# A change to a kernel

A Trainium2 kernel in raw Bass. Each change is traced through the code before it is run; then its result is given, and at the end why.

## The inputs

From the reference program:

~~~python
D_MODEL = 1024
BATCH = 1
SEQ = 1024
DEPTH = 1
CHUNK = 64
Q_BLOCK = 128
HEAD_DIM = 64
A_HEADS = 4
A_VDIM = 2 * HEAD_DIM
B_HEADS = 8
B_LEFT_CHUNKS = 8
B_BAND = (B_LEFT_CHUNKS + 1) * CHUNK
B_REL_CLIP = 128
C_HEADS = 8
T5_BUCKETS = 32
T5_MAX_DIST = 2048
N_BRANCH = 3
A_QK_W = A_HEADS * 2 * HEAD_DIM
A_V_W = A_HEADS * A_VDIM
B_W = B_HEADS * HEAD_DIM
C_W = C_HEADS * HEAD_DIM
IN_WIDTH = 2 * A_QK_W + A_V_W + 3 * B_W + 3 * C_W + C_HEADS + N_BRANCH * D_MODEL
D_FF = -(-8 * D_MODEL // (3 * 256)) * 256
RMS_EPS = 1e-6
NEG_INF = -1e30
kernel_name = "hybrid_gated_diff_band_forget_block"
_drawn_inputs = setup_inputs
def setup_inputs(seed: int = 0) -> dict:
    key = jax.random.key(seed)
    ks = jax.random.split(key, 20)
    f32 = jnp.float32
    nrm = lambda k, shape, s: jax.random.normal(k, shape, f32) * s
    return {
        "x": nrm(ks[0], (BATCH, SEQ, D_MODEL), 1.0),
        "norm_mix_g": 1.0 + nrm(ks[1], (DEPTH, D_MODEL), 0.05),
        "w_in": nrm(ks[2], (DEPTH, D_MODEL, IN_WIDTH), D_MODEL ** -0.5),
        "b_forget": jax.random.uniform(ks[3], (DEPTH, C_HEADS), f32, 2.0, 6.0),
        "diff_lambda": nrm(ks[4], (DEPTH, 4, HEAD_DIM), 0.1),
        "diff_subln_g": 1.0 + nrm(ks[5], (DEPTH, A_VDIM), 0.05),
        "t5_table": nrm(ks[6], (T5_BUCKETS, A_HEADS), 0.5),
        "b_rel_table": nrm(ks[7], (DEPTH, B_REL_CLIP + CHUNK, B_HEADS), 0.5),
        "w_br_a": nrm(ks[8], (DEPTH, A_V_W, D_MODEL), A_V_W ** -0.5),
        "w_br_b": nrm(ks[9], (DEPTH, B_W, D_MODEL), B_W ** -0.5),
        "w_br_c": nrm(ks[10], (DEPTH, C_W, D_MODEL), C_W ** -0.5),
        "w_out": nrm(ks[11], (DEPTH, D_MODEL, D_MODEL), D_MODEL ** -0.5),
        "norm_ffn_g": 1.0 + nrm(ks[12], (DEPTH, D_MODEL), 0.05),
        "w_gate_up": nrm(ks[13], (DEPTH, D_MODEL, 2 * D_FF), D_MODEL ** -0.5),
        "w_down": nrm(ks[14], (DEPTH, D_FF, D_MODEL), D_FF ** -0.5),
        "final_norm_g": 1.0 + nrm(ks[15], (D_MODEL,), 0.05),
    }
def setup_inputs(seed=0):
    import zlib
    import numpy as np
    out = dict(_drawn_inputs(seed))
    spreads = {}
    factors = {'diff_lambda': 50.801}
    for name, (base, spread) in spreads.items():
        noise = np.random.default_rng([zlib.crc32(name.encode()), seed]).standard_normal(out[name].shape)
        drawn = base * np.exp(spread * noise) if base else spread * noise
        out[name] = __import__('jax').numpy.asarray(drawn.astype(out[name].dtype))
    for name, factor in factors.items():
        out[name] = (out[name] * factor).astype(out[name].dtype)
    return out
~~~

## The kernel

This version passes the check below. Parts that the changes do not touch are left out, as marked.

~~~python
import math
from contextlib import ExitStack
import numpy as np
import concourse.bass as bass
from concourse import mybir
F32 = mybir.dt.float32
F32R = mybir.dt.float32r
ALU = mybir.AluOpType
ACT = mybir.ActivationFunctionType
AX = mybir.AxisListType
P = 128
D = 1024
# ... lines 13 to 15 left out
HALF = 512
# ... lines 17 to 33 left out
UNITS = 12
UPB = UNITS // N_BRANCH
STEPS = 16
GROUPS = 8
BAND_TILES = 5
A_SPAN = T
B_SPAN = BAND_TILES * P
A_VEC = A_SPAN + P - 1
B_VEC = B_SPAN + P - 1
EARLY_UNITS = 2
def place_of(branch, s):
    if branch == 0:
        return divmod(s, 2)
    return 2 * (s // 4) + s % 2, s % 4 // 2
def tiles_of(branch, i):
    if branch == 1:
        first = max(0, i - BAND_TILES + 1)
        return first, i + 1 - first
    return 0, i + 1
def chunks_of(branch, i):
    n = tiles_of(branch, i)[1]
    return [n] if n <= 4 else [(n + 1) // 2, n // 2]
def turns_of(branch):
    return [s for s in range(STEPS) if branch > 0 or s % 2 == 1]
def chunks_through(branch, s):
    return sum(len(chunks_of(branch, place_of(branch, x)[0])) for x in turns_of(branch) if x <= s)
def halves_of(n):
    return (1, n * P) if n <= 4 else (2, n * P // 2)
UNIT_CHUNKS = [chunks_through(b, STEPS - 1) for b in range(N_BRANCH)]
UNIT_OUTS = 8
assert all(c % 2 == 0 for c in UNIT_CHUNKS)
V_CHUNKS = 2
PIECE_K = 2
# ... lines 67 to 75 stand in the diff
assert PIECES_BEFORE + sum(PIECES_AT) == 6 * GROUP_PIECES
def counts(b, it, du):
    unit = UPB * b + du + 2 * it
    local = du + 2 * it
    chunks = sum(UNIT_CHUNKS[:b]) * UPB + UNIT_CHUNKS[b] * local
    return dict(unit=unit, local=local, step=STEPS * unit, chunks=chunks, outs=UNIT_OUTS * unit,
                banks=chunks + V_CHUNKS * unit)
def build(nc, x, norm_mix_g, w_in, b_forget, diff_lambda, diff_subln_g, t5_table, b_rel_table,
          w_br_a, w_br_b, w_br_c, w_out, norm_ffn_g, w_gate_up, w_down, final_norm_g,
          t5_onehot, rel_onehot, out):
    scratch = dict(
        vec_a=nc.dram_tensor("vec_a_scratch", (A_HEADS, A_VEC), F32, kind="Internal").ap(),
        vec_b=nc.dram_tensor("vec_b_scratch", (B_HEADS, B_VEC), F32, kind="Internal").ap(),
        bias_a=nc.dram_tensor("bias_a_scratch", (P, A_HEADS, A_VEC), F32, kind="Internal").ap(),
        bias_b=nc.dram_tensor("bias_b_scratch", (P, B_HEADS, B_VEC), F32, kind="Internal").ap(),
        neg_c=nc.dram_tensor("neg_c_scratch", (C_HEADS, T), F32, kind="Internal").ap(),
        heads_a=nc.dram_tensor("heads_a_scratch", (T, BR_W), F32, kind="Internal").ap(),
        heads_bc=nc.dram_tensor("heads_bc_scratch", (N_BRANCH - 1, UPB, P, T), F32, kind="Internal").ap(),
    )
    x_tiles = x[0].rearrange("(t p) d -> p t d", p=P)
    w_in_k = w_in[0].rearrange("(k p) n -> p k n", p=P)
    with ExitStack() as whole:
        sb = lambda name, shape, dt=F32: whole.enter_context(nc.sbuf_tensor(name, shape, dt))
        keep = dict(
            ident_r=sb("ident_r", [P, P], F32R),
            c_col=sb("c_col", [P, TT * C_HEADS]), neg_lam=sb("neg_lam", [P, 1]),
            gain_mix=sb("gain_mix", [P, KT]), gain_sub=sb("gain_sub", [P, 1]),
            gain_ffn=sb("gain_ffn", [P, KT]),
            h_hi=sb("h_hi", [P, KT, T], F32R), h_lo=sb("h_lo", [P, KT, T], F32R),
            bias=sb("bias", [P, 2, 2, T]),
            gate_first=sb("gate_first", [P, T]),
            w_raw=sb("w_raw", [P, 2, KT, P]),
            w_hi=sb("w_hi", [P, 2, KT, P], F32R), w_lo=sb("w_lo", [P, 2, KT, P], F32R),
        )
        keep["heads_stored"] = whole.enter_context(nc.semaphore("heads_stored"))
        ps = whole.enter_context(nc.psum_tensor("ps", [P, 8 * HALF], F32))
        block_norm(nc, ps, keep, scratch, x_tiles, norm_mix_g, w_in_k, b_forget, diff_lambda,
                   diff_subln_g, t5_table, b_rel_table, norm_ffn_g, t5_onehot, rel_onehot)
        block_attention(nc, ps, keep, scratch, w_in_k, w_br_b)
        with ExitStack() as late:
            merged = late.enter_context(nc.sbuf_tensor("merged", [P, KT * T], F32))
            keep["act_hi"] = late.enter_context(nc.sbuf_tensor("act_hi", [P, BR_K, T], F32R))
            keep["act_lo"] = late.enter_context(nc.sbuf_tensor("act_lo", [P, BR_K, T], F32R))
            block_merge(nc, ps, keep, scratch, merged, w_in_k, (w_br_a, w_br_b, w_br_c), w_out)
            block_ffn(nc, ps, keep, merged, x_tiles, w_out, w_gate_up, w_down, final_norm_g, out)
def bank(ps, n, width=HALF, rows=P):
    return ps[0:rows, n * HALF:n * HALF + width]
# ... lines 123 to 126 left out
def block_norm(nc, ps, keep, scratch, x_tiles, norm_mix_g, w_in_k, b_forget, diff_lambda, diff_subln_g,
               t5_table, b_rel_table, norm_ffn_g, t5_onehot, rel_onehot):
    h_hi, h_lo = keep["h_hi"], keep["h_lo"]
    with ExitStack() as ctx:
        sb = lambda name, shape, dt=F32: ctx.enter_context(nc.sbuf_tensor(name, shape, dt))
        sem = lambda name: ctx.enter_context(nc.semaphore(name))
# ... lines 133 to 198 left out
        def _(act):
# ... lines 200 to 217 left out
            for g in range(2 * KT):
                half, k = divmod(g, KT)
                act.wait_ge(turned, g + 1)
                nc.scalar.activation(h_hi[:, k, half * HALF:(half + 1) * HALF], bank(ps, g % 4), ACT.Copy,
                                     scale=keep["gain_mix"][:, k:k + 1]).then_inc(h_hi_done, 1)
# ... lines 223 to 227 left out
            for half in range(2):
                act.wait_ge(logit, half + 1)
                nc.scalar.activation(z[:, half * HALF:(half + 1) * HALF], bank(ps, 4 + half, rows=C_HEADS), ACT.Identity,
# ... lines 231 to 236 left out
        def _(dve):
# ... lines 238 to 242 left out
            for n, (lo, hi) in enumerate(a_cuts):
                dve.wait_ge(vec_ready, n + 1)
                nc.vector.tensor_copy(t5_vec[:, lo:hi], bank(ps, n, hi - lo, A_HEADS)).then_inc(vec_out, 1)
            for n, (lo, hi) in enumerate(b_cuts):
                dve.wait_ge(vec_ready, len(a_cuts) + n + 1)
                nc.vector.tensor_copy(rel_vec[:, lo:hi], bank(ps, 4 + n, hi - lo, B_HEADS)).then_inc(vec_out, 1)
# ... lines 249 to 251 left out
            for j in range(2):
                nc.vector.tensor_tensor_reduce(
                    out=lam_prod[:, j, :], in0=lam_in[:, 2 * j * HD:(2 * j + 1) * HD],
                    in1=lam_in[:, (2 * j + 1) * HD:(2 * j + 2) * HD], scale=1.0, scalar=0.0,
# ... lines 256 to 268 left out
            for g in range(2 * KT):
# ... lines 270 to 272 left out
                nc.vector.scalar_tensor_tensor(out=h_lo[part], in0=bank(ps, g % 4), scalar=keep["gain_mix"][:, k:k + 1],
# ... lines 274 to 286 left out
            nc.vector.tensor_copy(keep["c_col"][:, :], bank(ps, 6, TT * C_HEADS)).then_inc(c_out, 1)
        @block.tensor
        def _(pe):
            pe.wait_ge(tables_loaded, 96)
            for n, (lo, hi) in enumerate(a_cuts):
                nc.tensor.matmul(bank(ps, n, hi - lo, A_HEADS), t5[:, :], t5_hot[:, lo:hi], start=True, stop=True).then_inc(vec_ready, 1)
            for n, (lo, hi) in enumerate(b_cuts):
                nc.tensor.matmul(bank(ps, 4 + n, hi - lo, B_HEADS), rel[:, 0, :], rel_hot[:, 0, lo:hi], start=True, stop=False)
                nc.tensor.matmul(bank(ps, 4 + n, hi - lo, B_HEADS), rel[0:REL_ROWS - P, 1, :], rel_hot[0:REL_ROWS - P, 1, lo:hi],
# ... lines 296 to 298 left out
            for half in range(2):
                for k in range(KT):
# ... lines 301 to 304 left out
                    for j in range(4):
                        last = nc.tensor.transpose(bank(ps, g % 4)[:, j * P:(j + 1) * P],
# ... lines 307 to 310 left out
                for k in range(KT):
                    pe.wait_ge(h_lo_done, half * KT + k + 1)
                    last = three_passes(nc, bank(ps, 4 + half, rows=C_HEADS), wf_hi[:, k, :], wf_lo[:, k, :],
# ... lines 314 to 316 left out
            for half in range(2):
                cols = slice(half * HALF, (half + 1) * HALF)
                for k in range(KT):
                    three_passes(nc, bank(ps, half), keep["w_hi"][:, 0, k, :], keep["w_lo"][:, 0, k, :],
                                 h_hi[:, k, cols], h_lo[:, k, cols], k == 0, k == KT - 1)
            pe.wait_ge(cum_done, 1)
            for i in range(TT):
                last = nc.tensor.transpose(ps[:, 6 * HALF + i * C_HEADS:6 * HALF + (i + 1) * C_HEADS],
                                           cum[:, i * P:(i + 1) * P], ident[0:C_HEADS, 0:C_HEADS])
            last.then_inc(c_turned, 1)
def newton_rstd(nc, link, rstd, mean, root, inv, tmp):
    link(nc.vector.reciprocal(inv, root))
    link(nc.vector.tensor_tensor(tmp, inv, inv, ALU.mult))
    link(nc.vector.tensor_tensor(tmp, tmp, mean, ALU.mult))
    link(nc.vector.tensor_scalar(tmp, tmp, -0.5, 1.5, ALU.mult, ALU.add))
    link(nc.vector.tensor_tensor(rstd, inv, tmp, ALU.mult))
def block_attention(nc, ps, keep, scratch, w_in_k, w_br_b):
    h_hi, h_lo, ident = keep["h_hi"], keep["h_lo"], keep["ident_r"][:, :].bitcast(F32)
    with ExitStack() as ctx:
        sb = lambda name, shape, dt=F32: ctx.enter_context(nc.sbuf_tensor(name, shape, dt))
        sem = lambda name: ctx.enter_context(nc.semaphore(name))
        q_st = sb("q_stack", [P, 2, 2, T], F32R)
        k_st = sb("k_stack", [P, 2, 4, T], F32R)
        v_st = sb("v_split", [P, 2, TT, 2 * P], F32R)
        v_fm = keep["gate_first"]
        bias = keep["bias"]
        w_raw, w_hi, w_lo = keep["w_raw"], keep["w_hi"], keep["w_lo"]
        with ExitStack() as first:
            sa = lambda name, shape, dt=F32: first.enter_context(nc.sbuf_tensor(name, shape, dt))
            probs_a = sa("probs_a", [P, 4, T])
            pta_hi, pta_lo = sa("probs_ta_hi", [P, 4, HALF], F32R), sa("probs_ta_lo", [P, 4, HALF], F32R)
        probs_bc = sb("probs_bc", [P, 3, T])
        ptb_hi, ptb_lo = sb("probs_tb_hi", [P, 2, TT, 2 * P], F32R), sb("probs_tb_lo", [P, 2, TT, 2 * P], F32R)
        heads = sb("heads_out", [P, T])
# ... lines 351 to 357 stand in the diff
        proj_ready, proj_hi, proj_out = sem("proj_ready"), sem("proj_hi"), sem("proj_out")
        k_shifted = sem("k_shifted")
        bias_loaded = [sem("bias_loaded0"), sem("bias_loaded1")]
        bias_cut, bias_masked = sem("bias_cut"), sem("bias_masked")
        scores_ready, scores_read, shift_ready = sem("scores_ready"), sem("scores_read"), sem("shift_ready")
        scores_seen = sem("scores_seen")
        probs_ready, rinv_ready, ratio_ready, mixed = sem("probs_ready"), sem("rinv_ready"), sem("ratio_ready"), sem("maps_mixed")
        scaled = sem("probs_scaled")
        turned, turned_hi, turned_out = sem("chunk_turned"), sem("chunk_hi"), sem("chunk_out")
        pv_chunk, pv_group, o_low_ready, o_out = sem("pv_chunk"), sem("pv_group"), sem("o_low_ready"), sem("o_out")
        heads_loaded = sem("first_heads_loaded")
        mask_made, causal_done = sem("mask_made"), sem("causal_done")
        heads_stored = keep["heads_stored"]
        scores = [ps[:, m * 2 * HALF:(m + 1) * 2 * HALF] for m in range(2)]
        def scores_view(s, n):
            pieces, width = halves_of(n)
            return scores[s % 2].rearrange("p (h c) -> p h c", h=2)[:, 0:pieces, 0:width]
        def row_view(row, n):
            return row.rearrange("p (h c) -> p h c", h=halves_of(n)[0])
        def probs_of(b, s):
            return probs_a[:, s % 4, :] if b == 0 else probs_bc[:, s % 3, :]
        turn_bank = [bank(ps, 4), bank(ps, 5)]
        pv_bank = bank(ps, 7)
# ... lines 381 to 387 stand in the diff
            i = 2 * (g // 2)
            first = tiles_of(b, i)[0]
            return first, i + 2 - first
        def turned_place(pt, b, i, m, tile, size):
            at = tiles_of(b, i)[0] + tile - keys_of(b, 2 * (i // 2))[0]
            return pt[:, m, at:at + size, (i % 2) * P:(i % 2 + 1) * P]
        PART = [1, 0, 2]
        LAST_SLAB = 3 * UNITS - 1
        block = ctx.enter_context(nc.Block())
        @block.sync
        def _(sp):
            def load_slab(w):
                unit, j = divmod(w, 3)
                b, u = divmod(unit, UPB)
                col = b * BR_COLS + PART[j] * BR_W + u * P
                sp.wait_ge(w_split, w - 1)
                sp.dma_start(w_raw[:, w % 2, :, :], w_in_k[:, :, col:col + P]).then_inc(w_loaded[w % 2], 16)
            def load_bias(unit):
                b, u = divmod(unit, UPB)
                dst = bias[:, unit % 2, :, :]
                if b == 0:
                    src = bass.AP(scratch["bias_a"].tensor, u * A_VEC + P - 1, [[A_HEADS * A_VEC - 1, P], [0, 2], [1, A_SPAN]])
                elif b == 1:
                    dst = bias[:, unit % 2, :, T - B_SPAN:T]
                    src = bass.AP(scratch["bias_b"].tensor, 2 * u * B_VEC + P - 1,
                                  [[B_HEADS * B_VEC - 1, P], [B_VEC, 2], [1, B_SPAN]])
                else:
                    src = bass.AP(scratch["neg_c"].tensor, 2 * u * T, [[0, P], [T, 2], [1, T]])
                sp.dma_start(dst, src).then_inc(bias_loaded[unit % 2], 16)
            def shift_k(unit):
                sp.wait_ge(proj_out, 6 * unit + 2)
                buf = k_st[:, unit % 2, :, :].bitcast(F32)
                sp.dma_start(buf[HD:P, 0:2, :], buf[0:HD, 0:2, :]).then_inc(k_shifted, 16)
                sp.dma_start(buf[0:HD, 2:4, :], buf[HD:P, 2:4, :]).then_inc(k_shifted, 16)
            def store_heads(unit):
                b, u = divmod(unit, UPB)
                if b == 0:
                    sp.wait_ge(o_out, UNIT_OUTS * (unit + 1))
                    sp.dma_start(scratch["heads_a"].rearrange("(t p) f -> p t f", p=P)[:, :, u * P:(u + 1) * P],
                                 heads.rearrange("p (t f) -> p t f", f=P)).then_inc(heads_stored, 16)
                else:
                    sp.wait_ge(o_out, UNIT_OUTS * (unit + 1))
# ... lines 430 to 437 left out
            for unit in range(UNITS):
# ... lines 439 to 448 left out
                elif unit + 2 == UNITS:
# ... lines 450 to 495 left out
        def _(act):
# ... lines 497 to 499 left out
            def project_out(unit, g, par):
                cols, src = slice((g % 2) * HALF, (g % 2 + 1) * HALF), proj_bank(unit, g)
                act.wait_ge(proj_ready, 6 * unit + (g + 1))
                if isinstance(unit, int) and unit == UNITS:
                    nc.scalar.activation(keep["gate_first"][:, cols], src, ACT.Copy).then_inc(proj_out, 1)
                elif g >= 4:
                    nc.scalar.activation(v_fm[:, cols], src, ACT.Copy).then_inc(proj_out, 1)
                elif g < 2:
                    nc.scalar.activation(k_st[0:HD, par, 0, cols], src[0:HD, :], ACT.Copy).then_inc(proj_hi, 1)
                    nc.scalar.activation(k_st[HD:P, par, 2, cols], src[HD:P, :], ACT.Copy).then_inc(proj_hi, 1)
                else:
                    nc.scalar.activation(q_st[0:HD, par, 0, cols], src[0:HD, :], ACT.Copy, scale=HD ** -0.5).then_inc(proj_hi, 1)
                    nc.scalar.activation(q_st[HD:P, par, 1, cols], src[HD:P, :], ACT.Copy, scale=HD ** -0.5).then_inc(proj_hi, 1)
            def v_hi(b, c, lc, par):
                act.wait_ge(turned, c["banks"] + (lc + 1))
                if b == 0:
                    dst = v_st[:, par, 4 * lc:4 * lc + 4, 0:P]
                    src = turn_bank[lc % 2].rearrange("p (t f) -> p t f", t=4)
                else:
                    dst = v_st[:, par, 4 * lc:4 * lc + 4, :].rearrange("p t (m x f) -> p t m x f", m=2, x=2)[:, :, :, 0, :]
                    src = turn_bank[lc % 2].rearrange("p (t m f) -> p t m f", t=4, m=2)
                nc.scalar.activation(dst, src, ACT.Copy).then_inc(turned_hi, 1)
            def exp(b, c, s):
                n = tiles_of(b, place_of(b, s)[0])[1] * P
                if b == 2:
                    act.wait_ge(shift_ready, STEPS * (c["unit"] - 2 * UPB) + (s + 1))
                else:
                    act.wait_ge(scores_read, c["step"] + (s + 1))
                row = probs_of(b, s)[:, 0:n]
                nc.scalar.activation(row, row, ACT.Exp, scale=-1.0,
                                     bias=(shift if b == 2 else neg_max)[:, s % 4:s % 4 + 1],
                                     accum_out=rowsum[:, s % 4:s % 4 + 1]).then_inc(probs_ready, 1)
            def chunks_hi(b, c, s):
                done, tile = chunks_through(b, s - 1), 0
                i, m = place_of(b, s)
                for j, size in enumerate(chunks_of(b, i)):
                    lc = done + j
                    act.wait_ge(turned, c["banks"] + (V_CHUNKS + lc + 1))
                    if b == 0:
                        if lc >= 4:
                            act.wait_ge(pv_chunk, c["chunks"] + (lc - 3))
                        nc.scalar.activation(pta_hi[:, lc % 4, 0:size * P], turn_bank[lc % 2][:, 0:size * P], ACT.Copy).then_inc(turned_hi, 1)
                    else:
                        nc.scalar.activation(turned_place(ptb_hi, b, i, m, tile, size),
                                             turn_bank[lc % 2][:, 0:size * P].rearrange("p (t q) -> p t q", q=P),
                                             ACT.Copy).then_inc(turned_hi, 1)
                    tile += size
            def o_low_a(c, i):
# ... lines 548 to 554 stand in the diff
                act.wait_ge(pv_group, GROUPS * (c["unit"] - UPB) + (g + 1))
                nc.scalar.activation(o_low[near, :], pv_half(g)[far, :], ACT.Copy).then_inc(o_low_ready, 1)
            def unit_body(b, it, du, last=False):
                c = counts(b, it, du)
                slab = 3 * (c["unit"] + 1)
                turns = turns_of(b)
                exp(b, c, 0)
                exp(b, c, 1)
# ... lines 563 to 572 stand in the diff
                        project_out(c["unit"] + 1, EVAC_AT[s], 1 - du)
                    if s in turns:
                        chunks_hi(b, c, s)
                    if s + 2 < STEPS:
                        exp(b, c, s + 2)
                    if last and s == 3:
                        act.wait_ge(w_loaded[1], 8 * LAST_SLAB + 24)
                        nc.scalar.activation(w_hi[:, 1, 0:BR_K, :], w_raw[:, 1, 0:BR_K, :], ACT.Copy).then_inc(w_hi_done, 1)
                    if not last and s in SPLIT_AT:
                        j = SPLIT_AT[s]
# ... lines 583 to 588 stand in the diff
            split_hi(2, 0, 1)
            project_out(0, 2, 0)
            project_out(0, 3, 0)
            split_hi(3, 1, 1)
            act.wait_ge(proj_out, 4)
            project_out(0, 4, 0)
            project_out(0, 5, 0)
            for b in range(2):
                with act.Fori(0, UPB // 2) as it:
                    unit_body(b, it, 0)
                    unit_body(b, it, 1)
            unit_body(2, 0, 0)
            unit_body(2, 0, 1)
            unit_body(2, 1, 0)
            unit_body(2, 1, 1, last=True)
        @block.vector
        def _(dve):
            def project_low(unit, g, par):
                cols, src = slice((g % 2) * HALF, (g % 2 + 1) * HALF), proj_bank(unit, g)
                if g >= 4:
                    return
                dve.wait_ge(proj_hi, 8 * unit + (2 * g + 1))
                if g < 2:
                    nc.vector.tensor_tensor(k_st[0:HD, par, 1, cols], src[0:HD, :],
                                            k_st[0:HD, par, 0, cols].bitcast(F32), ALU.subtract)
                    dve.wait_ge(proj_hi, 8 * unit + (2 * g + 2))
                    nc.vector.tensor_tensor(k_st[HD:P, par, 3, cols], src[HD:P, :],
                                            k_st[HD:P, par, 2, cols].bitcast(F32), ALU.subtract).then_inc(proj_out, 1)
                else:
                    nc.vector.scalar_tensor_tensor(out=q_st[HD:P, par, 0, cols], in0=src[0:HD, :], scalar=HD ** -0.5,
                                                   in1=q_st[0:HD, par, 0, cols].bitcast(F32), op0=ALU.mult, op1=ALU.subtract)
                    dve.wait_ge(proj_hi, 8 * unit + (2 * g + 2))
                    nc.vector.scalar_tensor_tensor(out=q_st[0:HD, par, 1, cols], in0=src[HD:P, :], scalar=HD ** -0.5,
                                                   in1=q_st[HD:P, par, 1, cols].bitcast(F32), op0=ALU.mult,
                                                   op1=ALU.subtract).then_inc(proj_out, 1)
# ... lines 624 to 633 left out
            def read_scores(b, c, s):
# ... lines 635 to 645 left out
                nc.vector.tensor_tensor_reduce(out=row_view(probs_of(b, s)[:, 0:n * P], n), in0=scores_view(s, n),
                                               in1=row_view(window, n), scale=-1.0,
                                               scalar=3.0e38, op0=ALU.add, op1=ALU.min,
                                               accum_out=neg_max[:, col]).then_inc(scores_read, 1)
                if b == 2:
                    h = 2 * c["local"] + m
                    c_q = keep["c_col"][:, i * C_HEADS + h:i * C_HEADS + h + 1]
                    dve.wait_ge(scores_read, c["step"] + (s + 1))
                    nc.vector.tensor_scalar(shift[:, col], neg_max[:, col], c_q, c_q, ALU.subtract, ALU.add).then_inc(shift_ready, 1)
            def chunks_low(b, c, s):
                done, tile = chunks_through(b, s - 1), 0
                i, m = place_of(b, s)
                for j, size in enumerate(chunks_of(b, i)):
                    lc = done + j
                    dve.wait_ge(turned_hi, c["banks"] + (V_CHUNKS + lc + 1))
                    if b == 0:
                        nc.vector.tensor_tensor(pta_lo[:, lc % 4, 0:size * P], turn_bank[lc % 2][:, 0:size * P],
                                                pta_hi[:, lc % 4, 0:size * P].bitcast(F32), ALU.subtract).then_inc(turned_out, 1)
                    else:
                        nc.vector.tensor_tensor(turned_place(ptb_lo, b, i, m, tile, size),
                                                turn_bank[lc % 2][:, 0:size * P].rearrange("p (t q) -> p t q", q=P),
                                                turned_place(ptb_hi, b, i, m, tile, size).bitcast(F32),
                                                ALU.subtract).then_inc(turned_out, 1)
                    tile += size
            def scale_probs(b, c, s):
                turns = STEPS * (c["unit"] - UPB) + (s + 1)
                row = probs_of(b, s)[:, 0:tiles_of(b, place_of(b, s)[0])[1] * P]
                dve.wait_ge(probs_ready, c["step"] + (s + 1))
                nc.vector.reciprocal(rinv[:, s % 4:s % 4 + 1], rowsum[:, s % 4:s % 4 + 1]).then_inc(rinv_ready, 1)
                dve.wait_ge(rinv_ready, UPB * UNIT_OUTS + turns)
                nc.vector.tensor_scalar(row, row, rinv[:, s % 4:s % 4 + 1], None, ALU.mult).then_inc(scaled, 1)
            def mix_maps(c, i):
# ... lines 678 to 686 stand in the diff
                                               in1=probs_a[:, q, 0:n], op0=ALU.mult, op1=ALU.add).then_inc(mixed, 1)
            def heads_room(c):
                dve.wait_ge(heads_stored, 16 * (c["unit"] + 1))
            def o_out_a(c, i):
                if i == 0:
# ... lines 692 to 698 stand in the diff
                if g == 0:
                    heads_room(c)
                dve.wait_ge(o_low_ready, c["outs"] + (g + 1))
                nc.vector.tensor_tensor(heads[near, g // 2 * 2 * P:(g // 2 + 1) * 2 * P], pv_half(g)[near, :],
                                        o_low[near, :], ALU.add).then_inc(o_out, 1)
            def unit_body(b, it, du, project=True):
                c = counts(b, it, du) | {"par": du}
                turns = turns_of(b)
                if b < 2:
                    dve.wait_ge(bias_masked, c["unit"] + 1)
                    if b == 1:
                        dve.wait_ge(bias_cut, c["local"] + 1)
                else:
                    dve.wait_ge(bias_loaded[du], 16 * (c["unit"] // 2 + 1))
                read_scores(b, c, 0)
                read_scores(b, c, 1)
                for lc in range(V_CHUNKS):
                    v_low(b, c, lc, du)
# ... lines 717 to 726 stand in the diff
                        project_low(c["unit"] + 1, EVAC_AT[s], 1 - du)
                    if s + 2 < STEPS:
                        read_scores(b, c, s + 2)
                    if b > 0 and s + 1 < STEPS:
# ... lines 731 to 736 stand in the diff
            nc.vector.tensor_copy(causal_r[:, :], mask_tile).then_inc(causal_done, 1)
            for b in range(2):
                with dve.Fori(0, UPB // 2) as it:
                    unit_body(b, it, 0)
                    unit_body(b, it, 1)
            unit_body(2, 0, 0)
            unit_body(2, 0, 1)
            unit_body(2, 1, 0)
            unit_body(2, 1, 1, project=False)
        @block.tensor
        def _(pe):
            def piece(unit, n, slot):
                g, part = divmod(n, GROUP_PIECES)
                j = g // 2
                cols = slice((g % 2) * HALF, (g % 2 + 1) * HALF)
# ... lines 752 to 758 stand in the diff
                if part == GROUP_PIECES - 1:
                    last.then_inc(proj_ready, 1)
            def score(b, c, s, last):
                i, m = place_of(b, s)
                par = c["par"]
                first, n = tiles_of(b, i)
                pieces, width = halves_of(n)
                if s == 0:
                    pe.wait_ge(proj_out, 6 * c["unit"] + 4)
                    pe.wait_ge(k_shifted, 32 * c["unit"] + 32)
# ... lines 769 to 775 stand in the diff
                    diagonal = b == 2 and piece == pieces - 1
                    dst = scores[s % 2][:, piece * HALF:piece * HALF + width]
                    nc.tensor.matmul(dst, q, k_st[:, par, 2 * m, keys], start=True, stop=False)
                    last_one = nc.tensor.matmul(dst, q, k_st[:, par, 2 * m + 1, keys], start=False, stop=not diagonal)
                    if diagonal:
                        last_one = nc.tensor.matmul(dst[:, width - P:width], keep["ident_r"][:, :], causal_r[:, :],
                                                    start=False, stop=True)
                last_one.then_inc(scores_ready, 1)
            def turn_v(c):
                pe.wait_ge(proj_out, 6 * c["unit"] + 6)
                for lc in range(V_CHUNKS):
                    for j in range(4):
                        last = nc.tensor.transpose(turn_bank[lc % 2][:, j * P:(j + 1) * P],
                                                   v_fm[:, (4 * lc + j) * P:(4 * lc + j + 1) * P], ident[:, :])
                    last.then_inc(turned, 1)
            def turn_probs(b, c, s):
                done = chunks_through(b, s - 1)
                i = place_of(b, s)[0]
                if b == 0:
                    pe.wait_ge(mixed, c["outs"] + (i + 1))
                    src = probs_a[:, 2 * (i % 2), :]
                else:
                    pe.wait_ge(scaled, STEPS * (c["unit"] - UPB) + (s + 1))
                    src = probs_of(b, s)
                tile = 0
                for j, size in enumerate(chunks_of(b, i)):
                    lc = done + j
                    pe.wait_ge(turned_out, c["banks"] + (V_CHUNKS + lc - 1))
                    for x in range(size):
                        last = nc.tensor.transpose(turn_bank[lc % 2][:, x * P:(x + 1) * P],
                                                   src[:, tile * P:(tile + 1) * P], ident[:, :])
                        tile += 1
                    last.then_inc(turned, 1)
            def times_v_a(c, i):
                done = chunks_through(0, 2 * i)
                n = i + 1
                tile = 0
                if i >= 1:
                    pe.wait_ge(o_out, c["outs"] + i)
                for j, size in enumerate(chunks_of(0, i)):
                    lc = done + j
                    pe.wait_ge(turned_out, c["banks"] + (V_CHUNKS + lc + 1))
                    for x in range(size):
                        v = v_st[:, c["par"], tile, :]
                        nc.tensor.matmul(pv_bank[:, 0:2 * P], pta_hi[:, lc % 4, x * P:(x + 1) * P], v,
                                         start=tile == 0, stop=False)
                        last = nc.tensor.matmul(pv_bank[:, 0:2 * P], pta_lo[:, lc % 4, x * P:(x + 1) * P], v,
                                                start=False, stop=tile == n - 1)
                        tile += 1
                    last.then_inc(pv_chunk, 1)
            def times_v_bc(b, c, g):
                i, m = 2 * (g // 2), g % 2
                first, n = keys_of(b, g)
                if g >= 2:
                    pe.wait_ge(o_out, c["outs"] + (g - 1))
                elif b == 1 and g == 0:
                    pe.wait_ge(o_out, c["outs"])
                pe.wait_ge(turned_out, c["banks"] + (V_CHUNKS + chunks_through(b, 2 * g + 1)))
                both = [k for k in range(n) if first + k <= i and first + k >= tiles_of(b, i + 1)[0]]
                one = [k for k in range(n) if k not in both]
                for k in both + one:
                    lo = 0 if first + k <= i else P
                    hi = 2 * P if first + k >= tiles_of(b, i + 1)[0] else P
                    v = v_st[:, c["par"], first + k, m * P:(m + 1) * P]
                    nc.tensor.matmul(pv_half(g)[:, lo:hi], v, ptb_hi[:, m, k, lo:hi], start=k == both[0], stop=False)
                    last = nc.tensor.matmul(pv_half(g)[:, lo:hi], v, ptb_lo[:, m, k, lo:hi], start=False, stop=k == (both + one)[-1])
                last.then_inc(pv_group, 1)
            def unit_body(b, it, du, last=False):
                c = counts(b, it, du) | {"par": du}
                turns = turns_of(b)
                pieces_at = LAST_PIECES_AT if last else PIECES_AT
                done = [0]
                def next_pieces(n):
                    for _ in range(n):
                        slab = done[0] // (2 * GROUP_PIECES)
                        piece(c["unit"] + 1, done[0], (1 + du + slab) % 2)
                        done[0] += 1
                score(b, c, 0, last)
                score(b, c, 1, last)
                if not last:
                    next_pieces(PIECES_BEFORE_V)
                turn_v(c)
                if not last:
                    next_pieces(PIECES_BEFORE - PIECES_BEFORE_V)
                for s in range(STEPS + 1):
                    if s + 2 < STEPS:
                        score(b, c, s + 2, last)
                    if s in turns:
                        turn_probs(b, c, s)
                    next_pieces(pieces_at[s])
                    if s >= 2 and s % 2 == 0:
                        if b == 0:
# ... lines 868 to 882 left out
def block_merge(nc, ps, keep, scratch, merged, w_in_k, w_br, w_out):
    h_hi, h_lo, ident = keep["h_hi"], keep["h_lo"], keep["ident_r"][:, :].bitcast(F32)
    with ExitStack() as ctx:
        sb = lambda name, shape, dt=F32: ctx.enter_context(nc.sbuf_tensor(name, shape, dt))
        sem = lambda name: ctx.enter_context(nc.semaphore(name))
# ... lines 888 to 921 left out
        def turn_view(t):
            return bank(ps, 4 + t % 4 if isinstance(t, int) else 4).rearrange("p (k f) -> p k f", k=BR_K)
# ... lines 924 to 963 left out
        def _(act):
# ... lines 965 to 976 left out
            def o_high(b, t):
# ... lines 978 to 981 left out
                nc.scalar.activation(o_hi[b % 2][:, :, bass.ds(t * P, P)], turn_view(t), ACT.Copy,
                                     scale=keep["gain_sub"][:, :]).then_inc(o_hi_done, 1)
            def tile_body(b, nt, q):
# ... lines 985 to 994 left out
                for half in range(2):
# ... lines 996 to 998 left out
                    src = keep["gate_first"][:, half * HALF:(half + 1) * HALF] if isinstance(q, int) and q == 0 else bank(ps, half)
# ... lines 1000 to 1020 left out
        def _(dve):
# ... lines 1022 to 1029 left out
            def o_low(b, t):
# ... lines 1031 to 1062 left out
            def tile_body(b, nt, q):
                if isinstance(q, int) and q == 0:
                    gate_low(1)
                    for t in range(TURNS):
                        o_low(0, t)
                if b and isinstance(nt, int) and nt == 0:
                    o_low(b, TURNS - 1)
# ... lines 1070 to 1072 left out
                if b < N_BRANCH - 1 and not (isinstance(nt, int) and nt == 0):
                    o_low(b + 1, nt - 1)
                if isinstance(q, int) and q == LAST:
                    split_first()
                elif not (isinstance(q, int) and q == 0):
                    gate_low(q + 1)
                for half in range(2):
# ... lines 1080 to 1082 left out
                    nc.vector.tensor_tensor(prod[:, half, :] if b else dst, bank(ps, 2 + half), sig[:, half, :],
# ... lines 1084 to 1104 left out
        def _(pe):
# ... lines 1106 to 1111 left out
            def gate(q, halves=(0, 1)):
                pe.wait_ge(g_split, q + 1)
                for half in halves:
                    cols = slice(half * HALF, (half + 1) * HALF)
                    for k in range(KT):
                        last = three_passes(nc, bank(ps, half), g_hi[:, k, :], g_lo[:, k, :],
                                            h_hi[:, k, cols], h_lo[:, k, cols], k == 0, k == KT - 1)
                    last.then_inc(gate_ready, 1)
            def tile_body(b, nt, q):
# ... lines 1121 to 1125 left out
                elif isinstance(q, int) and q == 1:
# ... lines 1127 to 1134 left out
                for half in range(2):
                    cols = slice(half * HALF, (half + 1) * HALF)
                    for k in range(BR_K):
                        last = three_passes(nc, bank(ps, 2 + half), b_hi[:, k, :], b_lo[:, k, :],
# ... lines 1139 to 1142 left out
def block_ffn(nc, ps, keep, merged, x_tiles, w_out, w_gate_up, w_down, final_norm_g, out):
# ... lines 1144 to 1148 left out
    with ExitStack() as ctx:
        sb = lambda name, shape, dt=F32: ctx.enter_context(nc.sbuf_tensor(name, shape, dt))
        sem = lambda name: ctx.enter_context(nc.semaphore(name))
# ... lines 1152 to 1183 left out
        def turn_bank(g):
            return bank(ps, 4 * (g // KT) + g % 4)
# ... lines 1186 to 1237 left out
        def slot_free(eng, kind, i):
            if kind in (D0, D1):
                eng.wait_ge(down_ready, OUTS * i + OUTS * OUT_GROUPS)
            elif kind in (D0_LAST, D1_LAST):
                eng.wait_ge(gate_ready if kind == D0_LAST else up_ready, 4 * PAIRS)
            elif kind in (G0, U0):
# ... lines 1244 to 1248 left out
        def _(act):
# ... lines 1250 to 1254 left out
            def silu_part(i, j):
                for half in range(2):
# ... lines 1257 to 1260 left out
                    nc.scalar.activation(silu[:, half, :], bank(ps, half), ACT.Silu).then_inc(silu_done, 1)
# ... lines 1262 to 1289 left out
            def h_high(half):
                for k in range(KT):
                    g = half * KT + k
                    act.wait_ge(turned, g + 1)
                    nc.scalar.activation(h_hi[:, k, half * HALF:(half + 1) * HALF], turn_bank(g), ACT.Copy,
                                         scale=keep["gain_ffn"][:, k:k + 1]).then_inc(h2_hi, 1)
# ... lines 1296 to 1329 left out
        def _(dve):
# ... lines 1331 to 1340 left out
            def add_group(group, outputs=range(OUTS)):
                for o in outputs:
# ... lines 1343 to 1345 left out
                    nc.vector.tensor_tensor(res[:, t, cols], res[:, t, cols], bank(ps, 4 + o % 4), ALU.add).then_inc(added, 1)
            def hid_part(i, par, j):
                for half in range(2):
# ... lines 1349 to 1353 left out
                    nc.vector.tensor_tensor(hid[:, half, :], bank(ps, 2 + half), silu[:, half, :], ALU.mult).then_inc(hid_done, 1)
# ... lines 1355 to 1374 left out
            def scale(half, tiles):
# ... lines 1376 to 1407 left out
            scale(0, range(0, 2))
            add_group(group, [11])
            scale(0, range(2, 4))
# ... lines 1411 to 1416 left out
            scale(1, range(4))
# ... lines 1418 to 1455 left out
        def _(pe):
            def down(group, a, w, outputs=range(OUTS)):
                for o in outputs:
# ... lines 1459 to 1462 left out
                    for kk in range(2):
                        last = three_passes(nc, bank(ps, 4 + o % 4), a[kk][0][:, rows], a[kk][1][:, rows],
# ... lines 1465 to 1469 left out
            def up(slab, base_bank, ready, halves=(0, 1)):
# ... lines 1471 to 1474 left out
                for half in halves:
# ... lines 1476 to 1478 left out
                    for k in range(KT):
                        last = three_passes(nc, bank(ps, base_bank + half), wh[:, k, :], wl[:, k, :],
# ... lines 1481 to 1558 left out
~~~

## The check

Each version is built for the chip and then run in the instruction-level simulator with its race detector on. The run must end, and the outputs must be finite and agree with the reference within bounds. A version can fail by a data race, a semaphore race, a deadlock, NaN or inf, wrong values, a read of memory that it has not written, or a refusal by the build. The simulator fills memory that was never written with NaN and refuses most reads of bytes that still belong to an earlier tile.

## Change 1, to the kernel above

~~~diff
--- before.py
+++ after.py
@@ -67,9 +67,10 @@
 GROUP_PIECES = KT // PIECE_K
 PIECES_BEFORE = 4
 PIECES_BEFORE_V = 2
-PIECES_AT = [2, 2, 2, 2, 0, 2, 2, 0, 2, 2, 0, 1, 1, 1, 1, 0, 0]
-EVAC_AT = {0: 0, 2: 1, 4: 2, 7: 3, 10: 4, 16: 5}
-SPLIT_AT = {0: 1, 5: 2, 10: 3}
+PIECES_AT = [2, 2, 2, 2, 1, 1, 1, 1, 0, 1, 1, 1, 1, 1, 1, 2, 0]
+EVAC_AT = {0: 0, 2: 1, 4: 2, 8: 3, 13: 4, 16: 5}
+SPLIT_AT = {0: 1, 4: 2, 8: 3}
+PROJ_BANKS = (3, 6, 1, 6, 6, 6)
 LAST_PIECES_AT = [0, 1, 0, 1, 0, 1, 0, 1, 0, 1, 0, 1, 0, 1, 1, 0, 0]
 LAST_EVAC_AT = {8: 0, 16: 1}
 assert sum(LAST_PIECES_AT) == 2 * GROUP_PIECES
@@ -351,7 +352,8 @@
         o_low = sb("o_low", [P, 2 * P])
         causal_r = sb("causal_r", [P, P], F32R)
         mask_tile = heads[:, 0:P]
-        neg_max, shift, rowsum, rinv = (sb(n, [P, 4]) for n in ("neg_max", "shift", "rowsum", "rinv"))
+        neg_max, shift, rowsum = (sb(n, [P, 4]) for n in ("neg_max", "shift", "rowsum"))
+        rinv = sb("rinv", [P, 8])
         ratio = sb("ratio", [P, 2])
         w_loaded = [sem("w_loaded0"), sem("w_loaded1")]
         w_hi_done, w_split = sem("w_hi_done"), sem("w_split")
@@ -381,7 +383,7 @@
         def proj_bank(unit, g):
             if isinstance(unit, int) and unit in (0, UNITS):
                 return bank(ps, (0, 1, 2, 3, 5, 6)[g] if unit == 0 else 6)
-            return bank(ps, (3, 1, 6, 6, 6, 6)[g])
+            return bank(ps, PROJ_BANKS[g])
         def pv_half(g):
             return pv_bank[:, (g % 2) * 2 * P:(g % 2 + 1) * 2 * P]
         def keys_of(b, g):
@@ -548,7 +550,7 @@
                 act.wait_ge(pv_chunk, c["chunks"] + chunks_through(0, 2 * i + 1))
                 act.wait_ge(rinv_ready, c["outs"] + (i + 1))
                 nc.scalar.activation(o_low[:, i % 2 * P:(i % 2 + 1) * P], pv_bank[:, P:2 * P], ACT.Copy,
-                                     scale=rinv[:, 2 * (i % 2):2 * (i % 2) + 1]).then_inc(o_low_ready, 1)
+                                     scale=rinv[:, 2 * (i % 4):2 * (i % 4) + 1]).then_inc(o_low_ready, 1)
             def o_low_bc(c, g):
                 m = g % 2
                 near, far = slice(m * HD, (m + 1) * HD), slice((1 - m) * HD, (2 - m) * HD)
@@ -563,10 +565,6 @@
                 for lc in range(V_CHUNKS):
                     v_hi(b, c, lc, du)
                 for s in range(STEPS + 2):
-                    if b == 0 and s >= 3 and s % 2 == 1:
-                        o_low_a(c, (s - 3) // 2)
-                    if b > 0 and s >= 3 and s % 2 == 1:
-                        o_low_bc(c, (s - 3) // 2)
                     if last and s in LAST_EVAC_AT:
                         project_out(UNITS, LAST_EVAC_AT[s], 0)
                     elif not last and s in EVAC_AT:
@@ -583,6 +581,10 @@
                         odd = 3 * (du + 1) + j
                         act.wait_ge(proj_ready, 2 * (slab + (j - 1)))
                         split_hi(slab + j, odd % 2, 6 * b + 3 * it + odd // 2)
+                    if b == 0 and s >= 3 and s % 2 == 1:
+                        o_low_a(c, (s - 3) // 2)
+                    if b > 0 and s >= 3 and s % 2 == 1:
+                        o_low_bc(c, (s - 3) // 2)
             act.sem_inc(w_hi_done, 2)
             project_out(0, 0, 0)
             project_out(0, 1, 0)
@@ -678,9 +680,10 @@
                 q = 2 * (i % 2)
                 n = (i + 1) * P
                 dve.wait_ge(probs_ready, c["step"] + (2 * i + 2))
-                nc.vector.reciprocal(rinv[:, q:q + 2], rowsum[:, q:q + 2]).then_inc(rinv_ready, 1)
+                r = 2 * (i % 4)
+                nc.vector.reciprocal(rinv[:, r:r + 2], rowsum[:, q:q + 2]).then_inc(rinv_ready, 1)
                 dve.wait_ge(rinv_ready, c["outs"] + (i + 1))
-                nc.vector.tensor_scalar(ratio[:, i % 2:i % 2 + 1], rowsum[:, q:q + 1], rinv[:, q + 1:q + 2],
+                nc.vector.tensor_scalar(ratio[:, i % 2:i % 2 + 1], rowsum[:, q:q + 1], rinv[:, r + 1:r + 2],
                                         keep["neg_lam"][:, :], ALU.mult, ALU.mult).then_inc(ratio_ready, 1)
                 dve.wait_ge(ratio_ready, c["outs"] + (i + 1))
                 nc.vector.scalar_tensor_tensor(out=probs_a[:, q, 0:n], in0=probs_a[:, q + 1, 0:n], scalar=ratio[:, i % 2:i % 2 + 1],
@@ -692,7 +695,7 @@
                     heads_room(c)
                 dve.wait_ge(o_low_ready, c["outs"] + (i + 1))
                 nc.vector.scalar_tensor_tensor(out=heads[:, i * P:(i + 1) * P], in0=pv_bank[:, 0:P],
-                                               scalar=rinv[:, 2 * (i % 2):2 * (i % 2) + 1], in1=o_low[:, i % 2 * P:(i % 2 + 1) * P],
+                                               scalar=rinv[:, 2 * (i % 4):2 * (i % 4) + 1], in1=o_low[:, i % 2 * P:(i % 2 + 1) * P],
                                                op0=ALU.mult, op1=ALU.add).then_inc(o_out, 1)
             def o_out_bc(c, g):
                 near = slice((g % 2) * HD, (g % 2 + 1) * HD)
@@ -717,10 +720,6 @@
                 if b > 0:
                     scale_probs(b, c, 0)
                 for s in range(STEPS + 2):
-                    if b == 0 and s >= 3 and s % 2 == 1:
-                        o_out_a(c, (s - 3) // 2)
-                    if b > 0 and s >= 3 and s % 2 == 1:
-                        o_out_bc(c, (s - 3) // 2)
                     if b == 0 and s % 2 == 0 and s < STEPS:
                         mix_maps(c, s // 2)
                     if project and s in EVAC_AT:
@@ -731,6 +730,10 @@
                         scale_probs(b, c, s + 1)
                     if s in turns:
                         chunks_low(b, c, s)
+                    if b == 0 and s >= 3 and s % 2 == 1:
+                        o_out_a(c, (s - 3) // 2)
+                    if b > 0 and s >= 3 and s % 2 == 1:
+                        o_out_bc(c, (s - 3) // 2)
             for g in range(4):
                 project_low(0, g, 0)
             dve.wait_ge(mask_made, 2)
@@ -752,7 +755,8 @@
                 if part == 0 and g % 2 == 0:
                     pe.wait_ge(w_split, 3 * unit + (j + 1))
                 if part == 0 and not (isinstance(unit, int) and unit == 0):
-                    pe.wait_ge(proj_out, 6 * unit + g)
+                    same = [x for x in range(g) if PROJ_BANKS[x] == PROJ_BANKS[g]]
+                    pe.wait_ge(proj_out, 6 * unit + (same[-1] + 1 if same else 0))
                 for k in range(PIECE_K * part, PIECE_K * (part + 1)):
                     last = three_passes(nc, proj_bank(unit, g), w_hi[:, slot, k, :], w_lo[:, slot, k, :],
                                         h_hi[:, k, cols], h_lo[:, k, cols], k == 0, k == KT - 1)
@@ -769,7 +773,7 @@
                 if s >= 2:
                     pe.wait_ge(scores_read, c["step"] + (s - 1))
                 if s == STEPS // 2 and not last:
-                    pe.wait_ge(proj_out, 6 * c["unit"] + 8)
+                    pe.wait_ge(proj_out, 6 * c["unit"] + 9)
                 q = q_st[:, par, m, i * P:(i + 1) * P]
                 for piece in range(pieces):
                     keys = slice(first * P + piece * width, first * P + (piece + 1) * width)
~~~

### Trace

1. The hunks in order.
- Constants: `PIECES_AT`, `EVAC_AT`, `SPLIT_AT` retimed; new `PROJ_BANKS = (3, 6, 1, 6, 6, 6)`.
- `rinv` grows from [P, 4] to [P, 8].
- `proj_bank`: group 1 moves from bank 1 to 6, group 2 from bank 6 to 1.
- `o_low_a` reads `rinv` column `2 * (i % 4)`.
- ACT loop: `o_low_a`/`o_low_bc` move from the start of step s to its end (two hunks).
- `mix_maps` writes `rinv[:, r:r + 2]`, r = 2(i % 4).
- `o_out_a` reads `rinv` column `2 * (i % 4)`.
- DVE loop: `o_out_a`/`o_out_bc` move to the end of step s (two hunks).
- `piece`: the `proj_out` wait now names the last group in the same bank.
- `score` at s = 8 waits `proj_out >= 6*unit + 9`, before + 8.

2. Piece counts. `PIECES_AT` sums to 8 + 4 + 0 + 6 + 2 = 20; with `PIECES_BEFORE` 4 that is 24 = 6 × 4, so the assert holds. Pieces done after step s: before 4, s0 6, s1 8, s2 10, s3 12, s4 13, s5 14, s6 15, s7 16, s8 16, s9 17, s12 20, s14 22, s15 24. Groups end: g0 before the loop, g1 s1, g2 s3, g3 s7, g4 s12, g5 s15. Evacuations come at s = 0, 2, 4, 8, 13, 16, each one step after its group ends.

3. Weight slabs. `split_hi` for j = 1 at ACT s0 waits `proj_ready >= 2*slab` (groups of the current unit, done); PE needs it at g2, step 2. j = 2 at ACT s4 waits for `2*(slab+1)`, that is g1 of the next unit (PE s1), whose slot it overwrites; PE needs it at s9. j = 3 at ACT s8 waits for g3 (PE s7). The GpSimd half and the calls of the SP loads are in lines left out. The printed waits all point backwards in PE's order.

4. New `proj_out` waits, next unit U. g0: 6U; g1: 6U; g2: 6U; g3: 6U+2; g4: 6U+4; g5: 6U+5. Bank 6 for g1: last used by g5 of U−1, whose evacuation is increment 6U. g3 follows g1's evacuation, g4 follows g3's, g5 follows g4's. For U = `UNITS`, both groups use bank 6, but g1 waits only for 72, no longer 73. Does g1 of unit 12 overwrite g0 before ACT copies it?

5. That case by hand. `proj_bank(UNITS, g)` returns bank 6 for g = 0 and g = 1. `LAST_PIECES_AT` puts pieces 0..3 at s = 1, 3, 5, 7 (g0) and pieces 4..7 at s = 9, 11, 13, 14 (g1). ACT copies g0 at its step 8 (`LAST_EVAC_AT`), incrementing `proj_out` to 73. `same` for g = 1 is empty since `PROJ_BANKS[0] = 3` and `PROJ_BANKS[1] = 6`; the wait is `proj_out >= 72`, already met. So the direct edge is gone; an indirect one is needed before PE's `next_pieces` at s = 9.

6. Indirect edge. At PE step 9, `turn_probs(2, c, 9)` comes before `next_pieces`. It waits `turned_out >= banks + V_CHUNKS + lc − 1`, meaning chunk lc−2 is out. `place_of(2, s)`: i = 2(s // 4) + s % 2, so s8 gives i = 4 (5 tiles, chunks [3, 2]) and s9 gives i = 5 (6 tiles, chunks [3, 3]). The first chunk of s9 thus waits for the first chunk of s8 to be out. DVE's `chunks_low` for it waits on `turned_hi`, incremented by ACT's `chunks_hi(b, c, 8)`, which ACT issues after `project_out(UNITS, 0, 0)` in step 8. The Trainium skill, "PSUM — Partial Sum Buffer", calls the ScalarE queue strict FIFO; the later copy's completion follows the earlier read of bank 6. The chain ACT s8 copy → `turned_hi` → `turned_out` → PE s9 orders the read before the overwrite, and the suspicion closes.

7. Bank 1 for g2, written at PE s2–s3. Bank 1 is the second half of `scores[0]`, used by even s with two pieces (n > 4): even s ≥ 8 in every branch (b0 s8: i = 4; b1, b2 s8: i = 4). Previous reader: `read_scores` s14 of unit U−2 relative (the previous body). PE's `score(…, 2)` at step 0 waits `scores_read >= step + 1`, which passes all earlier-unit reads on DVE. Next writer: `score` 8 at PE step 6 waits 6·unit + 9 = g2's evacuation. Can increment 9 be another group's? Increments come from DVE for g0..g3 in order, ACT g4 needs PE g4 (s9 on), so 9 is g2's. ACT evacuates g2 at s4, DVE at s4: no cycle with PE step 6.

8. Bank 3 (g0), second half of `scores[1]`, is next written by `score` 9 at PE step 7, after the wait for +9, which includes g0. Odd s below 9 have i ≤ 3, one piece. Closed.

9. `proj_out` ambiguity. g4's copy (ACT s13) follows PE g4, which waited 6U+4; g5 waited 6U+5; next g0 waits 6(U+1). The increments stay chained.

10. Deadlock from the moved outputs, b = 0. PE s4 `times_v_a(1)` waits `o_out >= outs + 1`: DVE `o_out_a(0)` at end of s3, needing `o_low_a(0)` at end of ACT s3, needing `pv_chunk` from PE s2. Before it, ACT s3 needs `turned` from PE s3 and `scores_read` 5 (DVE s3, scores from PE s3). None needs PE s4. Middle: PE s9 begins g4 waiting 6U+4, given at DVE s8 after ACT s8, which needs PE s7. PE s13 starts g5, waiting ACT s13's copy, which comes first in ACT s13; ACT s12 needs `scores_read` 14 from DVE s12, scores from PE s12. ACT s16 needs g5 from PE s15. `chunks_hi` waits on `pv_chunk` for chunk lc−4, several steps back. For b > 0, `times_v_bc(g)` at PE s = 2g+2 waits for `o_out_bc(g−2)` at DVE s = 2g−1. No cycle appears.

11. `rinv`, b = 0. `mix_maps(i)` writes at DVE s = 2i; `o_out_a(i)` reads at end of s = 2i+3, `o_low_a(i)` before it. Columns repeat at i+4, written at s = 2i+8, after `o_out_a(i)` waited `o_low_ready`. Across units, columns 6:8 (i = 7, read at s17) are rewritten at s6; columns 0:2 (i = 4) were read at s11. All eight columns are written before being read; `scale_probs` uses columns 0..3 only.

12. `o_low` and `pv_bank`. `o_low_a(i)` waits on `pv_chunk`, after `times_v_a(i)` waited `o_out(i−1)`; bank 7 is not shared there. For b > 0, `pv_half` puts g and g+1 in bank 7: `times_v_bc(g)` at s = 2g+2 waits only for g−2, while `o_low_bc(g−1)`/`o_out_bc(g−1)` read bank 7 at s = 2g+1. PE's wait `turned_out` through chunk step 2g+1 comes from `chunks_low(2g+1)`. In the old order, `o_out_bc(g−1)` stood before `chunks_low(2g+1)` on DVE, so that wait covered it. Now it stands after.

13. That case with numbers. g = 1, PE s4: waits are `turned_out` through step 3 only (g < 2, no `o_out` wait). DVE runs `chunks_low(3)`, then `o_out_bc(0)`, reading `pv_half(0)[near]` in bank 7; ACT's `o_low_bc(0)` at end of s3 reads `pv_half(0)[far]`. PE s4's other waits: `scores_read >= step + 5` (DVE s2), `scaled` for s4 (DVE s3, before), `turned_out` of chunk lc−2, and `proj_out` >= 6U+2 for g3 (DVE s2). None follows `o_out_bc(0)`. PE writes `pv_half(1)`, all 128 partitions of bank 7. The Trainium skill, "PSUM — Partial Sum Buffer", says two engines on one bank and quadrant collide even at disjoint columns. The call of `times_v_bc` is in left-out lines; ACT's s = 2g+3 read and the chunk wait fix it after step 2g+1.

14. Weighing. Branch 0 and the projection banks close. From unit 4 on, PE's matmuls into bank 7 for group g are unordered with ACT's and DVE's reads of group g−1 in that bank, and both become ready right after `chunks_low(2g+1)`. The forecast is a PSUM bank conflict reported as a data race at unit 4, g = 1.

Verdict before the run: it fails with a data race (chance of passing: 14 in 100).

### Result

The version failed with a data race.

~~~text
PsumBankConflict: PSUM bank conflict (core 0): PE WRITE(ps) and the earlier Activation READ(ps) both use PSUM bank 7, partitions 64-95, and nothing orders them: the earlier instruction is Activation instruction #274 and engine PE is only synchronized with Activation instructions through #272.
Prior Instruction I-1483 : ACT Activation wait:S[pv_group]>=R[Activation_tmp_1480] out=[dt.float32@o_low_set:[[256, 64], [1, 256]]] in=[dt.float32@ps_set+265728:[[4096, 64], [1, 256]], 0, 1, 0] func=ActivationFunctionType.Copy  update:S[o_low_ready]++1
Current Instruction I-5933 :  PE Matmult wait:S[chunk_out]>=R[PE_tmp_5930] out=[dt.float32@ps_set+3840:[[4096, 128], [1, 256]]] in=[dt.float32r@probs_tb_hi_set+2048:[[4096, 128], [1, 256]], dt.float32r@v_split_set+128:[[4096, 128], [1, 128]]] start_tensor_calc=True stop_tensor_calc=False tile_size=(128, 128) tile_position=(0, 0) 
~~~

## Trying a fix

Steps 12 and 13 found it. PE's write at `ps_set+3840` is `pv_half(1)` in bank 7; Activation #274 is `o_low_bc(0)`'s copy, and `chunk_out` is `turned_out`, which no longer covers it. `times_v_bc` must wait for output g-1 itself, which keeps the moved order.

~~~diff
--- before.py
+++ after.py
@@ -831,6 +831,6 @@
                 i, m = 2 * (g // 2), g % 2
                 first, n = keys_of(b, g)
-                if g >= 2:
-                    pe.wait_ge(o_out, c["outs"] + (g - 1))
+                if g >= 1:
+                    pe.wait_ge(o_out, c["outs"] + g)
                 elif b == 1 and g == 0:
                     pe.wait_ge(o_out, c["outs"])
~~~

The wait for `outs + g` follows `o_out_bc(g - 1)`, which itself waits for ACT's copy, so both reads of bank 7 precede the write. For g = 0, `turned_out` of the new unit follows the previous unit's last output on DVE. The likely call at PE step 2g+2 needs only steps through 2g+1 of ACT and DVE, so no cycle appears. The next `o_out` increment needs this group. A second fault in left-out splits or loads is the remaining risk. Chance of passing: 89 in 100.

The patched version passed the check.

The pass confirms that waiting for output g−1 orders both evacuation reads before the bank 7 write in the simulator; the patched version was not run on a chip. "Activation #274 is `o_low_bc(0)`'s copy" is an inference: the printed offsets also fit `o_low_bc(2)` before group 3. This is a cure that keeps the moved outputs, giving up only the unsafe overlap of group g's matmuls with output g−1.

## Why change 1 failed

The rule comes from the Trainium skill, "PSUM — Partial Sum Buffer": two engines that access one bank and quadrant at the same time collide even at disjoint columns, raising an error and mostly giving readers wrong data. Before the change, `o_out_bc(g−1)` stood on DVE before `chunks_low(2g+1)`, so PE's `turned_out` wait covered both reads. A chip would be harmed whenever the two accesses overlap in time (not run).

The trace in hindsight. Steps 12 and 13 decided it.

Step 3 rested on left-out GpSimd and SP lines, and step 13 on the left-out call of `times_v_bc`. The patched version keeps the code of steps 3 to 11, apart from the `times_v_bc` wait named in step 10, and passed, which shows, for the simulator only, that nothing in that code fails the check.

To carry over. When a PSUM evacuation is moved later in its engine's loop, list the PE waits that covered it only through that engine's queue order. Recheck them for the next matmul into the same bank and quadrant, even at other columns.
